# A change to a kernel

A Trainium2 kernel in Tile for eight cores. Each change is traced through the code before it is run; then its result is given, and at the end why.

## The inputs

From the reference program:

~~~python
D_MODEL = 1024
BATCH = 1
SEQ = 1024
DEPTH = 1
N_MIXERS = 2
CHUNK = 64
NORM_EPS = 1e-6
ML_HEADS = 4
ML_QK_DIM = D_MODEL // (2 * ML_HEADS)
ML_V_DIM = D_MODEL // ML_HEADS
ML_QK_WIDTH = ML_HEADS * ML_QK_DIM
ML_V_WIDTH = ML_HEADS * ML_V_DIM
ML_PROJ = 2 * ML_QK_WIDTH + 2 * ML_V_WIDTH + 2 * ML_HEADS
ML_GATE_CAP = 15.0
GDN_K_HEADS = 8
GDN_V_HEADS = 16
GDN_HEAD_DIM = 128
GDN_KEY_WIDTH = GDN_K_HEADS * GDN_HEAD_DIM
GDN_VAL_WIDTH = GDN_V_HEADS * GDN_HEAD_DIM
GDN_CONV_DIM = 2 * GDN_KEY_WIDTH + GDN_VAL_WIDTH
GDN_CONV_WIDTH = 4
GDN_PROJ = GDN_CONV_DIM + GDN_VAL_WIDTH + 2 * GDN_V_HEADS
D_FF = ((8 * D_MODEL + 3 * 256 - 1) // (3 * 256)) * 256
N_ML_LAYERS = (DEPTH + N_MIXERS - 1) // N_MIXERS
N_GDN_LAYERS = DEPTH // N_MIXERS
kernel_name = 'hybrid_mlstm_gdn_adaln_block'
_drawn_inputs = setup_float32
def setup_float32(seed: int = 0) -> dict:
    key = jax.random.key(0)
    ks = jax.random.split(key, 20)
    f32 = jnp.float32
    def nrm(k, shape, scale):
        return jax.random.normal(k, shape, f32) * scale
    x = nrm(ks[0], (BATCH, SEQ, D_MODEL), 1.0)
    c = nrm(ks[1], (BATCH, D_MODEL), 1.0)
    ada_w = nrm(ks[2], (DEPTH, D_MODEL, 6 * D_MODEL), 0.5 * D_MODEL ** -0.5)
    ada_b = nrm(ks[3], (DEPTH, 6 * D_MODEL), 0.02)
    ml_w_in = nrm(ks[4], (N_ML_LAYERS, D_MODEL, ML_PROJ), D_MODEL ** -0.5)
    i_bias = nrm(ks[5], (N_ML_LAYERS, ML_HEADS), 0.1)
    f_bias = jnp.linspace(3.0, 6.0, ML_HEADS, dtype=f32)[None, :] + nrm(ks[6], (N_ML_LAYERS, ML_HEADS), 0.1)
    ml_b_if = jnp.concatenate([i_bias, f_bias], axis=-1)
    ml_norm_w = 1.0 + nrm(ks[7], (N_ML_LAYERS, ML_V_WIDTH), 0.02)
    ml_w_out = nrm(ks[8], (N_ML_LAYERS, ML_V_WIDTH, D_MODEL), ML_V_WIDTH ** -0.5)
    gdn_w_in = nrm(ks[9], (N_GDN_LAYERS, D_MODEL, GDN_PROJ), D_MODEL ** -0.5)
    gdn_conv_w = nrm(ks[10], (N_GDN_LAYERS, GDN_CONV_WIDTH, GDN_CONV_DIM), GDN_CONV_WIDTH ** -0.5)
    gdn_a_log = jnp.log(jax.random.uniform(ks[11], (N_GDN_LAYERS, GDN_V_HEADS), f32, 1.0, 16.0))
    dt = jnp.exp(jax.random.uniform(ks[12], (N_GDN_LAYERS, GDN_V_HEADS), f32,
                                    math.log(1e-3), math.log(1e-1)))
    gdn_dt_bias = dt + jnp.log(-jnp.expm1(-dt))
    gdn_norm_w = 1.0 + nrm(ks[13], (N_GDN_LAYERS, GDN_HEAD_DIM), 0.02)
    gdn_w_out = nrm(ks[14], (N_GDN_LAYERS, GDN_VAL_WIDTH, D_MODEL), GDN_VAL_WIDTH ** -0.5)
    ffn_w_gate_up = nrm(ks[15], (DEPTH, D_MODEL, 2 * D_FF), D_MODEL ** -0.5)
    ffn_w_down = nrm(ks[16], (DEPTH, D_FF, D_MODEL), D_FF ** -0.5)
    final_norm_w = 1.0 + nrm(ks[17], (D_MODEL,), 0.02)
    return {'x': x, 'c': c, 'ada_w': ada_w, 'ada_b': ada_b,
            'ml_w_in': ml_w_in, 'ml_b_if': ml_b_if, 'ml_norm_w': ml_norm_w, 'ml_w_out': ml_w_out,
            'gdn_w_in': gdn_w_in, 'gdn_conv_w': gdn_conv_w, 'gdn_a_log': gdn_a_log,
            'gdn_dt_bias': gdn_dt_bias, 'gdn_norm_w': gdn_norm_w, 'gdn_w_out': gdn_w_out,
            'ffn_w_gate_up': ffn_w_gate_up, 'ffn_w_down': ffn_w_down, 'final_norm_w': final_norm_w}
def setup_float32(seed=0):
    import zlib
    import numpy as np
    out = dict(_drawn_inputs(seed))
    spreads = {}
    factors = {}
    for name, (base, spread) in spreads.items():
        noise = np.random.default_rng([zlib.crc32(name.encode()), seed]).standard_normal(out[name].shape)
        drawn = base * np.exp(spread * noise) if base else spread * noise
        out[name] = jnp.asarray(drawn.astype(out[name].dtype))
    for name, factor in factors.items():
        out[name] = (out[name] * factor).astype(out[name].dtype)
    return out
def setup_inputs():
    return {k: jnp.asarray(v).astype(jnp.bfloat16) for k, v in setup_float32(0).items()}
~~~

## The kernel

This version passes the check below. Lines that stand in the diff are not repeated here, as marked.

~~~python
import concourse.bass as bass
import concourse.tile as tile
from concourse import mybir
from concourse.libnrt import PhysicalAddress, get_dma_mask_from_physical, logical_to_physical_core_id
from concourse.masks import make_identity, make_upper_triangular
from concourse.kernels.custom_comms.mesh import tile_mesh_allgather_device, tile_mesh_alltoall_device
from concourse.kernels.custom_comms.operand import DstId, remote_transfer
AF = mybir.ActivationFunctionType
OP = mybir.AluOpType
F32 = mybir.dt.float32
BF = mybir.dt.bfloat16
AX = mybir.AxisListType
ALL = ("core_a", "core_b", "hbm")
GROUPS = [list(range(8))]
P = 128
KT = 8
EPS = 1e-6
FF = 2816
FH = FF // 2
NJ = FH // P
EARLY = ("ada", "wq", "wk", "wv", "M", "cmg", "qT", "kT", "Ed", "v_sb", "so", "zeros", "xn", "wg")
def input_shard_spec():
    return {
        "ada_w": (None, ALL, None),
        "c": (None, ALL),
    }
def route(arm, rank):
    lg = arm.logical % 128
    src = arm.pa.phys
    dst = logical_to_physical_core_id(lg - lg % 8 + rank, arm.node_id_4 & 1, trn_type="TRN2")
    pa = PhysicalAddress.from_phys(dst)
    mask = get_dma_mask_from_physical(src, dst)
    return DstId(rid=pa.rid, pnc=pa.pnc), mask
def after(tc, ins, other, sync=True):
# ... lines 35 to 43 stand in the diff
            after(self.tc, load, one, sync=False)
        if self.load is not None:
            after(self.tc, load, self.load, sync=False)
        self.load, self.since = load, []
# ... lines 48 to 58 stand in the diff
    def __call__(self, out, in_, hold=None):
        ins = self.tc.nc.sync.dma_start(out, in_)
        if self.last is not None:
            after(self.tc, ins, self.last, sync=False)
        if hold is not None:
            after(self.tc, ins, hold)
        self.last = ins
        return ins
def kernel(tc, ins, outs):
    nc = tc.nc
# ... lines 69 to 80 stand in the diff
            return (pool or (early if name in EARLY or name.startswith("pt") or name.startswith("hT") else const)).tile(
                shape, dt, name=name)
        ada = T_([P, 6144], BF, "ada")
        ccol = T_([P, 1], BF, "ccol")
        load(ada[:, 0:2048], ins["ada_w"][0][:, 0:2048])
        nc.scalar.dma_start(ccol[:], ins["c"].rearrange("o p -> p o"))
        pid = nc.sync.partition_id()
        hd = pid // 2
        fh = (pid % 2) * FH
        xown = T_([P, 1024], BF, "xown")
        load(xown[:], x[bass.ds(pid * 128, 128), :])
        wg = T_([P, KT, 8], BF, "wg")
        nc.scalar.dma_start(wg[:], w_in[:, :, 3072:3080])
        adab = T_([56, P], BF, "adab")
        load(adab[0:48, :], ins["ada_b"][0].rearrange("(c p) -> c p", p=P))
# ... lines 96 to 106 stand in the diff
            else:
# ... lines 108 to 172 stand in the diff
                                   scale=sc1[:, k:k + 1])
# ... lines 174 to 180 stand in the diff
            incs = [cc.remote_dma_broadcast_einops(hT[c][:].rearrange("p r k t -> p r (k t)"),
                                                   hc[c][:].rearrange("p k t -> p (k t)"),
                                                   remote_sem=cc.sems[c], repeat="R p f -> S p R f")
# ... lines 184 to 234 stand in the diff
        wgu = T_([P, KT, 2, FH], BF, "wgu")
        wd = T_([P, NJ, 1024], BF, "wd")
        load(wv[:, :, 0:128], w_in[:, :, bass.ds(pid * 128 + 1024, 128)], gcol_done)
        load(wv[:, :, 128:256], w_in[:, :, bass.ds(pid * 128 + 2048, 128)])
        load(ada[:, 2048:4096], ins["ada_w"][0][:, 2048:4096])
        load(ada[:, 4096:6144], ins["ada_w"][0][:, 4096:6144])
        wosrc = ins["ml_w_out"][0].rearrange("(k p) n -> p k n", p=P)
        gsrc = ins["ffn_w_gate_up"][0].rearrange("(k p) (g n) -> p k g n", p=P, g=2)
        dsrc = ins["ffn_w_down"][0]
        for q in range(4):
            load(wout[:, 2 * q:2 * q + 2, :], wosrc[:, 2 * q:2 * q + 2, :])
        load(fnw[:], ins["final_norm_w"][:].partition_broadcast(P))
        bulk = []
        for j0, w in ((0, 6 * P), (6 * P, 5 * P)):
            for k in range(KT):
                bulk.append((wgu[:, k, :, j0:j0 + w], gsrc[:, k, :, bass.ds(fh + j0, w)]))
        for j in range(NJ):
            bulk.append((wd[:, j, :], dsrc[bass.ds(fh + j * P, P), :]))
        def load_bulk(n, hold=None):
# ... lines 254 to 292 stand in the diff
        M = T_([P, 1024], F32, "M")
        cmg = T_([P, 8, P], F32, "cmg")
        nc.gpsimd.tensor_tensor(cmg[:, 0:4, :], cmask[:].unsqueeze(1).to_broadcast([P, 4, P]),
# ... lines 296 to 307 stand in the diff
        def scores(hf, js):
            for j in js:
# ... lines 310 to 441 stand in the diff
            with tc.collective(replica_groups=GROUPS, shared_outs=[d for d, _ in moves], sems=len(moves),
                               alternate_barrier_sems=True) as cc:
                for arm in tc.SwitchCoreId([mybir.EngineType.Pool], n=128):
                    to, mask = route(arm, arm.logical % 8 ^ 1)
                    assert mask == 0xFFFF
                    for q, (dst, src) in enumerate(moves):
                        cc.remote_dma_fused([remote_transfer(dst_ids=[to], dma_engine_mask=mask,
                                                             remote_sem=cc.sems[q].sem, src=src, dst=dst)])
                for q, (dst, _) in enumerate(moves):
                    cc.wait_inc(cc.sems[q], 16, acquire=[dst])
        to_partner([(h2T[c][:, 1, :, :], h2T[c][:, 0, :, :]) for c in range(2)])
        actT = T_([P, NJ, 256], BF, "actT", late)
        pgs = {}
        def gate_up(j, part):
# ... lines 456 to 467 stand in the diff
                    pgs[j] = psa.tile([P, 2, 256], F32, name="pg", tag="a")
                gate_up(j, part)
        for j in range(3):
            prod = product(j)
        load_bulk(NJ, prod)
        gate_row(grow[1], ms2[:, 24:32], "g2")
        for j in range(3, NJ):
            pgs[j] = psa.tile([P, 2, 256], F32, name="pg", tag="a")
            gate_up(j, slice(0, 2))
            product(j)
        act.table("natural_log_exp_and_others")
# ... lines 479 to 511 stand in the diff
        finish(1)
# ... lines 513 to 522 stand in the diff
        with tc.collective(replica_groups=GROUPS, shared_outs=[og[:]], sems=14, alternate_barrier_sems=True) as cc:
            for arm in tc.SwitchCoreId([mybir.EngineType.Pool], n=256):
                rank = arm.logical % 8
                if rank:
                    to, mask = route(arm, 0)
                    assert bin(mask).count("1") == (16 if rank < 4 else 8)
                    for h in range(2):
                        cc.remote_dma_fused([remote_transfer(dst_ids=[to], dma_engine_mask=mask,
                                                             remote_sem=cc.sems[7 * h + rank - 1].sem,
                                                             src=of[:, h, :], dst=og[:, rank - 1, h, :])])
                else:
                    cc.wait_entry_barrier(synchronizes=[og[:]])
                    for q in range(14):
                        r, h = q % 7, q // 7
                        cc.wait_inc(cc.sems[q], 16 if r < 3 else 8, acquire=[og[:, r, h, :]])
# ... lines 538 to 542 stand in the diff
~~~

## The check

Each version is built for the chip and then run in the instruction-level simulator with its race detector on. The run must end, and the outputs must be finite and agree with the reference within bounds. A version can fail by a data race, a semaphore race, a deadlock, NaN or inf, wrong values, a read of memory that it has not written, or a refusal by the build. The simulator fills memory that was never written with NaN and refuses most reads of bytes that still belong to an earlier tile. Tile gives a tile its slot at its first write; tiles of one tag take their slots in the order in which the code first writes them, while other ready work may be reordered; a deadlock over slots is found when the kernel is built.

## Change 1, to the kernel above

~~~diff
--- before.py
+++ after.py
@@ -35,9 +35,21 @@
     cls = mybir.DependencyClass.Sync if sync else mybir.DependencyClass.NoSync
     tc.add_manual_dep(ins.ins, other.ins.name, mybir.DependencyInfo(cls, mybir.DependencyReason.DATA),
                       reason="order")
-class Scalar:
+class Ordered:
+    def __init__(self, tc, eng):
+        self.tc, self.eng, self.ordered, self.last = tc, eng, False, None
+    def _run(self, ins):
+        if self.ordered and self.last is not None:
+            after(self.tc, ins, self.last, sync=False)
+        self.last = ins
+        return ins
+    def __getattr__(self, name):
+        fn = getattr(self.eng, name)
+        return lambda *a, **k: self._run(fn(*a, **k))
+class Scalar(Ordered):
     def __init__(self, tc):
-        self.tc, self.eng, self.load, self.since = tc, tc.nc.scalar, None, []
+        super().__init__(tc, tc.nc.scalar)
+        self.load, self.since = None, []
     def table(self, name):
         load = self.eng.preload_act_table_set(name)
         for one in self.since:
@@ -48,11 +60,7 @@
     def _run(self, ins):
         after(self.tc, ins, self.load, sync=False)
         self.since.append(ins)
-        return ins
-    def activation(self, *a, **k):
-        return self._run(self.eng.activation(*a, **k))
-    def copy(self, *a, **k):
-        return self._run(self.eng.copy(*a, **k))
+        return super()._run(ins)
 class Loads:
     def __init__(self, tc):
         self.tc, self.last = tc, None
@@ -69,12 +77,15 @@
     out = outs[0]
     x = ins["x"][0]
     act = Scalar(tc)
+    ve = Ordered(tc, nc.vector)
+    pe = Ordered(tc, nc.tensor)
     load = Loads(tc)
     w_in = ins["ml_w_in"][0].rearrange("(k p) n -> p k n", p=P)
     with tc.tile_pool(name="const", bufs=1) as const, \
          tc.tile_pool(name="work", bufs=2) as work, \
          tc.psum_pool(name="psa", bufs=4) as psa, \
-         tc.psum_pool(name="psw", bufs=2) as psw:
+         tc.tile_pool(name="ework", bufs=4) as ework, \
+         tc.psum_pool(name="psw", bufs=4) as psw:
         early_cm = tc.tile_pool(name="early", bufs=1)
         early = early_cm.__enter__()
         def T_(shape, dt, name, pool=None):
@@ -96,11 +107,14 @@
         load(adab[48:56, :], ins["ml_norm_w"][0].rearrange("(c p) -> c p", p=P))
         bif = T_([P, 8], BF, "bif")
         load(bif[:], ins["ml_b_if"][:].partition_broadcast(P))
+        wq = T_([P, KT, P], BF, "wq")
+        wk = T_([P, KT, P], BF, "wk")
+        load(wq[:], w_in[:, :, bass.ds(hd * 128, 128)])
         idb = T_([P, P], BF, "idb")
         make_identity(nc, idb[:])
         act.table("natural_log_exp_and_others")
         epsc = T_([P, 1], F32, "epsc")
-        nc.vector.memset(epsc[:], EPS)
+        ve.memset(epsc[:], EPS)
         def rsqrt(o, i, bias=None):
             if bias is None:
                 act.activation(o, i, AF.Ln)
@@ -108,65 +122,62 @@
                 act.activation(o, i, AF.Ln, bias=bias)
             act.activation(o, o, AF.Exp, scale=-0.5)
         cc_ = T_([P, 1], F32, "cc_")
-        nc.vector.tensor_scalar(cc_[:], ccol[:], -1.0, 80.0, OP.mult, OP.min)
+        ve.tensor_scalar(cc_[:], ccol[:], -1.0, 80.0, OP.mult, OP.min)
         ce = T_([P, 1], F32, "ce")
         act.activation(ce[:], cc_[:], AF.Exp)
-        nc.vector.tensor_scalar(ce[:], ce[:], 1.0, None, OP.add)
-        nc.vector.reciprocal(ce[:], ce[:])
+        ve.tensor_scalar(ce[:], ce[:], 1.0, None, OP.add)
+        ve.reciprocal(ce[:], ce[:])
         cact = T_([P, 1], BF, "cact")
-        nc.vector.tensor_tensor(cact[:], ccol[:], ce[:], OP.mult)
+        ve.tensor_tensor(cact[:], ccol[:], ce[:], OP.mult)
         def mod_part(lo, hi):
             n = hi - lo
             mps = psa.tile([P, n], F32, name=f"mps{lo}", tag="a")
             for q in range(n):
-                nc.tensor.matmul(mps[:, q:q + 1], ada[:, (lo + q) * P:(lo + q + 1) * P], cact[:],
+                pe.matmul(mps[:, q:q + 1], ada[:, (lo + q) * P:(lo + q + 1) * P], cact[:],
                                  start=True, stop=True)
             mp = T_([P, n], F32, f"mp{lo}")
-            mp_done = nc.vector.tensor_copy(mp[:], mps[:])
+            mp_done = ve.tensor_copy(mp[:], mps[:])
             mod_part.last = mp_done
             mall = T_([P, 8, n], F32, f"mall{lo}")
             tile_mesh_allgather_device(tc, mall[:], mp[:], "R p f -> S p R f", replica_groups=GROUPS)
             return mall
         def mod_sum(mall, lo, hi):
             ms = T_([P, hi - lo], F32, f"ms{lo}")
-            nc.vector.tensor_reduce(ms[:], mall[:].rearrange("p r f -> p f r"), AX.X, OP.add)
-            nc.vector.tensor_tensor(ms[:], ms[:], bcol[:, lo:hi], OP.add)
+            ve.tensor_reduce(ms[:], mall[:].rearrange("p r f -> p f r"), AX.X, OP.add)
+            ve.tensor_tensor(ms[:], ms[:], bcol[:, lo:hi], OP.add)
             return ms
         mall1 = mod_part(0, 16)
-        wq = T_([P, KT, P], BF, "wq")
-        wk = T_([P, KT, P], BF, "wk")
-        load(wq[:], w_in[:, :, bass.ds(hd * 128, 128)], mod_part.last)
-        load(wk[:], w_in[:, :, bass.ds(hd * 128 + 512, 128)])
+        load(wk[:], w_in[:, :, bass.ds(hd * 128 + 512, 128)], mod_part.last)
         bps = psa.tile([P, 56], BF, name="bps", tag="a")
-        nc.tensor.transpose(bps[:], adab[:], idb[:56, :56])
+        pe.transpose(bps[:], adab[:], idb[:56, :56])
         bcol = T_([P, 56], F32, "bcol")
-        nc.vector.tensor_copy(bcol[:], bps[:])
+        ve.tensor_copy(bcol[:], bps[:])
         sq = work.tile([P, 1024], BF, name="sq")
         r1 = T_([P, 1], F32, "r1")
         act.activation(sq[:], xown[:], AF.Square, scale=1.0 / 32.0, accum_out=r1[:])
         rsqrt(r1[:], r1[:], epsc[:])
         xn = T_([P, 1024], BF, "xn")
-        nc.vector.tensor_scalar(xn[:], xown[:], r1[:], None, OP.mult)
+        ve.tensor_scalar(xn[:], xown[:], r1[:], None, OP.mult)
         tps = [psa.tile([P, 4, P], BF, name=f"tp{c}", tag="a") for c in range(2)]
         for q in range(KT):
             k = (0, 2, 1, 3)[q // 2] * 2 + q % 2
-            nc.tensor.transpose(tps[k // 2 % 2][:, k // 4 * 2 + k % 2, :], xn[:, k * P:(k + 1) * P], idb[:])
+            pe.transpose(tps[k // 2 % 2][:, k // 4 * 2 + k % 2, :], xn[:, k * P:(k + 1) * P], idb[:])
         def warm(n, src):
             junk = psa.tile([P, 256], F32, name="junk", tag="a")
             for _ in range(n):
-                nc.tensor.matmul(junk[:, 0:src.free_size()], idb[:], src, start=True, stop=True)
+                pe.matmul(junk[:, 0:src.free_size()], idb[:], src, start=True, stop=True)
         warm(14, xn[:, 0:256])
         ms1 = mod_sum(mall1, 0, 16)
         sh1 = ms1[:, 0:8]
         sc1 = T_([P, 8], F32, "sc1")
-        nc.vector.tensor_scalar(sc1[:], ms1[:, 8:16], 1.0, None, OP.add)
+        ve.tensor_scalar(sc1[:], ms1[:, 8:16], 1.0, None, OP.add)
         hc = [T_([P, 2, P], BF, f"hc{c}") for c in range(4)]
         hT = [T_([P, 8, 2, P], BF, f"hT{c}") for c in range(4)]
         for c in range(4):
             for k2 in range(2):
                 k = 2 * c + k2
                 if c % 2 == 0:
-                    nc.vector.tensor_scalar(hc[c][:, k2, :], tps[0][:, c + k2, :], sc1[:, k:k + 1], sh1[:, k:k + 1],
+                    ve.tensor_scalar(hc[c][:, k2, :], tps[0][:, c + k2, :], sc1[:, k:k + 1], sh1[:, k:k + 1],
                                             OP.mult, OP.add)
                 else:
                     act.activation(hc[c][:, k2, :], tps[1][:, c - 1 + k2, :], AF.Identity, bias=sh1[:, k:k + 1],
@@ -174,7 +185,7 @@
         triu = T_([P, P], F32, "triu")
         make_upper_triangular(nc, triu[:])
         onesf = T_([P, P], F32, "onesf")
-        nc.vector.memset(onesf[:], 1.0)
+        ve.memset(onesf[:], 1.0)
         mg = T_([P, 8, 3], F32, "mg")
         ga = T_([P, 8, 3], F32, "ga")
         with tc.collective(replica_groups=GROUPS, shared_outs=[t[:] for t in hT] + [ga[:]], sems=5) as cc:
@@ -184,51 +195,50 @@
                     for c in range(4)]
             for c in range(4):
                 cc.wait_inc(cc.sems[c], incs[c], acquire=[hT[c][:]])
-            qp = psw.tile([P, 1024], F32, name="qp", tag="w")
-            kp = psw.tile([P, 1024], F32, name="kp", tag="w")
+            qp = [psw.tile([P, 512], F32, name="qp", tag="w") for _ in range(2)]
+            kp = [psw.tile([P, 512], F32, name="kp", tag="w") for _ in range(2)]
             def project(ks):
                 for k in ks:
                     for w, ps in ((wq, qp), (wk, kp)):
                         for hf in range(2):
-                            mm = nc.tensor.matmul(ps[:, hf * 512:(hf + 1) * 512], w[:, k, :],
+                            mm = pe.matmul(ps[hf][:], w[:, k, :],
                                                   hT[k // 2][:, 4 * hf:4 * hf + 4, k % 2, :],
                                                   start=(k == 0), stop=(k == KT - 1))
                 return mm
             gp = psa.tile([P, 8], F32, name="gp", tag="a")
             for k in range(KT):
-                nc.tensor.matmul(gp[:], hc[k // 2][:, k % 2, :], wg[:, k, :], start=(k == 0), stop=(k == KT - 1))
+                pe.matmul(gp[:], hc[k // 2][:, k % 2, :], wg[:, k, :], start=(k == 0), stop=(k == KT - 1))
             z = T_([P, 8], F32, "z")
-            nc.vector.tensor_tensor(z[:], gp[:], bif[:], OP.add)
-            nc.vector.tensor_scalar(z[:], z[:], 2.0 / 15.0, 80.0, OP.mult, OP.min)
+            ve.tensor_tensor(z[:], gp[:], bif[:], OP.add)
+            ve.tensor_scalar(z[:], z[:], 2.0 / 15.0, 80.0, OP.mult, OP.min)
             act.activation(z[:], z[:], AF.Exp)
-            nc.vector.tensor_scalar(z[:], z[:], 1.0, None, OP.add)
-            nc.vector.reciprocal(z[:], z[:])
-            nc.vector.tensor_scalar(z[:], z[:], -30.0, 15.0, OP.mult, OP.add)
+            ve.tensor_scalar(z[:], z[:], 1.0, None, OP.add)
+            ve.reciprocal(z[:], z[:])
+            ve.tensor_scalar(z[:], z[:], -30.0, 15.0, OP.mult, OP.add)
             L = T_([P, 4], F32, "L")
             act.activation(L[:], z[:, 4:8], AF.Exp, scale=-1.0)
             act.activation(L[:], L[:], AF.Ln, bias=1.0)
-            qk_first = project((0, 1))
+            pe.ordered = True
+            project((0, 1))
             lp = psa.tile([P, 2, 4], F32, name="lp", tag="a")
-            mm = nc.tensor.matmul(lp[:, 0, :], triu[:], L[:], start=True, stop=True)
-            after(tc, mm, qk_first, sync=False)
-            nc.tensor.matmul(lp[:, 1, :], onesf[:], L[:], start=True, stop=True)
+            pe.matmul(lp[:, 0, :], triu[:], L[:], start=True, stop=True)
+            pe.matmul(lp[:, 1, :], onesf[:], L[:], start=True, stop=True)
             mgv = mg[:].rearrange("p (h i) c -> p h i c", i=2)
             for i in range(2):
-                nc.vector.tensor_copy(mgv[:, :, i, 1], lp[:, 0, :])
-                nc.vector.tensor_copy(mgv[:, :, i, 2], lp[:, 1, :])
-                mg_done = nc.vector.tensor_tensor(mgv[:, :, i, 0], z[:, 0:4], mgv[:, :, i, 1], OP.add)
+                ve.tensor_copy(mgv[:, :, i, 1], lp[:, 0, :])
+                ve.tensor_copy(mgv[:, :, i, 2], lp[:, 1, :])
+                mg_done = ve.tensor_tensor(mgv[:, :, i, 0], z[:, 0:4], mgv[:, :, i, 1], OP.add)
             ig = cc.remote_dma_broadcast_einops(ga[:], mg[:], remote_sem=cc.sems[4], rearrange="R p S t -> S p R t")
             cc.wait_inc(cc.sems[4], ig, acquire=[ga[:]])
-            project(range(2, KT))
         zeros = T_([P, 512], F32, "zeros")
         nc.gpsimd.memset(zeros[:], 0.0)
         off = T_([P, 9], F32, "off")
-        nc.vector.memset(off[:, 0:1], 0.0)
-        nc.vector.tensor_tensor_scan(off[:, 1:9], zeros[:, 0:8], ga[:, :, 2], 0.0, OP.add, OP.add)
+        ve.memset(off[:, 0:1], 0.0)
+        ve.tensor_tensor_scan(off[:, 1:9], zeros[:, 0:8], ga[:, :, 2], 0.0, OP.add, OP.add)
         gcol = T_([P, 8], F32, "gcol")
-        gcol_done = nc.vector.tensor_tensor(gcol[:], ga[:, :, 0], off[:, 0:8], OP.add)
+        gcol_done = ve.tensor_tensor(gcol[:], ga[:, :, 0], off[:, 0:8], OP.add)
         em = T_([P, 8], F32, "em")
-        nc.vector.tensor_tensor(em[:], ga[:, :, 1], off[:, 0:8], OP.add)
+        ve.tensor_tensor(em[:], ga[:, :, 1], off[:, 0:8], OP.add)
         wv = T_([P, KT, 256], BF, "wv")
         wout = T_([P, KT, 1024], BF, "wout")
         fnw = T_([P, 1024], BF, "fnw")
@@ -254,39 +264,31 @@
             for q in range(n):
                 load(*bulk.pop(0), hold if q == 0 else None)
         load_bulk(6)
-        qT = T_([P, 1024], BF, "qT")
-        kT = T_([P, 1024], BF, "kT")
-        for hf in range(2):
-            sl = slice(hf * 512, (hf + 1) * 512)
-            act.activation(qT[:, sl], qp[:, sl], AF.Copy, scale=128.0 ** -0.5)
-            after(tc, nc.vector.tensor_copy(kT[:, sl], kp[:, sl]), gcol_done, sync=False)
         v_sb = T_([P, 8, 129], BF, "v_sb")
         nc.gpsimd.memset(v_sb[:, :, 128:129], 1.0)
         so = T_([P, 8, P], BF, "so")
-        s_last = [None]
         def vo(b2):
             ps = psa.tile([P, 2, 256], F32, name="vps", tag="a")
             for i in range(2):
                 b = 2 * b2 + i
                 for k in range(KT):
-                    mm = nc.tensor.matmul(ps[:, i, :], hT[k // 2][:, b, k % 2, :], wv[:, k, :],
-                                          start=(k == 0), stop=(k == KT - 1))
-                    if b == 0 and k == 0:
-                        after(tc, mm, s_last[0], sync=False)
-            nc.vector.tensor_copy(v_sb[:, 2 * b2:2 * b2 + 2, 0:128], ps[:, :, 0:128])
+                    pe.matmul(ps[:, i, :], hT[k // 2][:, b, k % 2, :], wv[:, k, :],
+                              start=(k == 0), stop=(k == KT - 1))
+            ve.tensor_copy(v_sb[:, 2 * b2:2 * b2 + 2, 0:128], ps[:, :, 0:128])
             act.activation(so[:, 2 * b2:2 * b2 + 2, :], ps[:, :, 128:256], AF.Tanh, scale=0.5)
-        act.table("exp_and_others")
         cmask = T_([P, P], F32, "cmask")
         nc.gpsimd.memset(cmask[:], 0.0)
         nc.gpsimd.affine_select(out=cmask[:], in_=cmask[:], compare_op=OP.is_ge, fill=1e30,
                                 base=0, pattern=[[1, P]], channel_multiplier=-1)
         idf = T_([P, P], F32, "idf")
         make_identity(nc, idf[:])
+        project(range(2, 6))
+        ve.ordered = act.ordered = True
         grs = []
         for hf in range(2):
             gr = psa.tile([P, 512], F32, name="gr", tag="a")
             for b in range(4):
-                gr_last = nc.tensor.matmul(gr[:, b * P:(b + 1) * P],
+                pe.matmul(gr[:, b * P:(b + 1) * P],
                                            gcol[:, 4 * hf + b:4 * hf + b + 1].to_broadcast([P, P]), idf[:],
                                            start=True, stop=True)
             grs.append(gr)
@@ -296,12 +298,25 @@
                                 gcol[:, 0:4].unsqueeze(2).to_broadcast([P, 4, P]), OP.subtract)
         nc.gpsimd.tensor_tensor(cmg[:, 4:8, :], cmask[:].unsqueeze(1).to_broadcast([P, 4, P]),
                                 gcol[:, 4:8].unsqueeze(2).to_broadcast([P, 4, P]), OP.subtract)
-        nc.vector.tensor_tensor_scan(M[:, 0:512], zeros[:], grs[0][:], 0.0, OP.max, OP.max)
-        nc.vector.tensor_tensor_scan(M[:, 512:1024], zeros[:], grs[1][:], M[:, 511:512], OP.max, OP.max)
+        project(range(6, 8))
+        mi = T_([P, 8, P], F32, "mi")
         for hf in range(2):
             hs = slice(4 * hf, 4 * hf + 4)
-            nc.vector.tensor_tensor(cmg[:, hs, :], cmg[:, hs, :],
-                                    M[:, hf * 512:(hf + 1) * 512].rearrange("p (a b) -> p a b", a=4), OP.add)
+            Mh = M[:, hf * 512:(hf + 1) * 512]
+            ve.tensor_tensor_scan(Mh, zeros[:], grs[hf][:], M[:, 511:512] if hf else 0.0, OP.max, OP.max)
+            Mh = Mh.rearrange("p (a b) -> p a b", a=4)
+            ve.tensor_tensor(cmg[:, hs, :], cmg[:, hs, :], Mh, OP.add)
+            nc.gpsimd.tensor_tensor(mi[:, hs, :], Mh, idf[:].unsqueeze(1).to_broadcast([P, 4, P]), OP.mult)
+        act.table("exp_and_others")
+        qT = T_([P, 1024], BF, "qT")
+        kT = T_([P, 1024], BF, "kT")
+        for hf in range(2):
+            sl = slice(hf * 512, (hf + 1) * 512)
+            act.activation(qT[:, sl], qp[hf][:], AF.Copy, scale=128.0 ** -0.5)
+            if hf:
+                act.copy(kT[:, sl], kp[hf][:])
+            else:
+                ve.tensor_copy(kT[:, sl], kp[hf][:])
         y = T_([P, 8, 130], BF, "y")
         yss = y[:].rearrange("p a b -> p (a b)").bitcast(F32).rearrange("p (a b) -> p a b", a=8)
         pts = {}
@@ -310,132 +325,136 @@
                 t0 = max(j * P, hf * 512)
                 w = (hf + 1) * 512 - t0
                 sps = psa.tile([P, 512], F32, name="sps", tag="a")
-                s_last[0] = nc.tensor.matmul(sps[:, 0:w], kT[:, j * P:(j + 1) * P], qT[:, t0:t0 + w], start=True, stop=True)
+                pe.matmul(sps[:, 0:w], kT[:, j * P:(j + 1) * P], qT[:, t0:t0 + w], start=True, stop=True)
                 pt = T_([P, 512], BF, f"pt{hf}_{j}")
                 pts[hf, j] = (pt, t0)
                 dd = 0
                 if j >= 4 * hf:
-                    nc.vector.tensor_tensor(pt[:, 0:P], sps[:, 0:P], Ed[:, j, :], OP.mult)
+                    ve.tensor_tensor(pt[:, 0:P], sps[:, 0:P], Ed[:, j, :], OP.mult)
                     dd = P
                 if w > dd:
-                    E = work.tile([P, 512], BF, name="E")
+                    E = ework.tile([P, 512], BF, name="E")
                     act.activation(E[:, dd:w], M[:, t0 + dd:t0 + w], AF.Exp, bias=gcol[:, j:j + 1], scale=-1.0)
-                    nc.vector.tensor_tensor(pt[:, dd:w], sps[:, dd:w], E[:, dd:w], OP.mult)
+                    ve.tensor_tensor(pt[:, dd:w], sps[:, dd:w], E[:, dd:w], OP.mult)
         Ed = T_([P, 8, P], BF, "Ed")
-        def values(hf):
-            nd = psw.tile([P, 4, 256], F32, name="nd", tag="w")
-            hs = slice(hf * 4, hf * 4 + 4)
-            for ti in range(4):
-                tt = hf * 4 + ti
+        dda = T_([P, 8], F32, "dda")
+        def values(tts):
+            hf, n = tts[0] // 4, len(tts)
+            nd = psw.tile([P, n, 256], F32, name="nd", tag="w")
+            hs = slice(tts[0], tts[0] + n)
+            for ti, tt in enumerate(tts):
                 for j in range(tt + 1):
                     pt, t0 = pts[hf, j]
                     o = tt * P - t0
-                    nc.tensor.matmul(nd[:, ti, 0:129], pt[:, o:o + P], v_sb[:, j, :], start=(j == 0), stop=(j == tt))
+                    pe.matmul(nd[:, ti, 0:129], pt[:, o:o + P], v_sb[:, j, :], start=(j == 0), stop=(j == tt))
+            den = nd[:, :, 128]
+            dd = dda[:, hs]
+            ve.scalar_tensor_tensor(dd, den, -1.0, em[:, hs], OP.mult, OP.max)
+            ve.tensor_tensor(dd, dd, den, OP.max)
+            ve.scalar_tensor_tensor(y[:, hs, 0:128], so[:, hs, :], 1.0, nd[:, :, 0:128], OP.add, OP.mult)
+            for ti, tt in enumerate(tts):
                 sqh = work.tile([P, P], BF, name="sqh")
-                act.activation(sqh[:], nd[:, ti, 0:128], AF.Square, scale=1.0 / 16.0,
-                                     accum_out=yss[:, tt, 64:65])
-            den = nd[:, :, 128]
-            dd = work.tile([P, 4], F32, name="dd")
-            nc.vector.scalar_tensor_tensor(dd[:], den, -1.0, em[:, hs], OP.mult, OP.max)
-            nc.vector.tensor_tensor(dd[:], dd[:], den, OP.max)
-            d2 = work.tile([P, 4], F32, name="d2")
-            nc.vector.scalar_tensor_tensor(d2[:], dd[:], 0.5 * EPS, dd[:], OP.mult, OP.mult)
-            nc.vector.scalar_tensor_tensor(y[:, hs, 0:128], so[:, hs, :], 1.0, nd[:, :, 0:128], OP.add, OP.mult)
-            nc.vector.tensor_tensor(yss[:, hs, 64], yss[:, hs, 64], d2[:], OP.add)
+                act.activation(sqh[:], nd[:, ti, 0:128], AF.Square, scale=1.0 / 16.0, accum_out=yss[:, tt, 64:65])
         act.activation(Ed[:, 0:4, :], cmg[:, 0:4, :], AF.Exp, scale=-1.0)
+        vo(0)
         scores(0, range(4))
-        vo(0)
+        vo(1)
         act.activation(Ed[:, 4:8, :], cmg[:, 4:8, :], AF.Exp, scale=-1.0)
         scores(1, range(0, 2))
-        vo(1)
+        mcol = T_([P, 8], F32, "mcol")
+        ve.tensor_reduce(mcol[:], mi[:], AX.X, OP.add)
+        ve.tensor_tensor(em[:], em[:], mcol[:], OP.subtract)
+        act.activation(em[:], em[:], AF.Exp)
+        values((0, 1))
+        vo(2)
         mall2 = mod_part(16, 48)
         scores(1, range(2, 4))
-        vo(2)
+        values((2, 3))
         scores(1, range(4, 6))
         vo(3)
         scores(1, range(6, 8))
-        mcp = psa.tile([P, 8], F32, name="mcp", tag="a")
-        for b in range(8):
-            nc.tensor.matmul(mcp[:, b:b + 1], M[0:1, b * P:(b + 1) * P], onesf[0:1, 0:1], start=True, stop=True)
-        nc.vector.tensor_tensor(em[:], em[:], mcp[:], OP.subtract)
-        act.activation(em[:], em[:], AF.Exp)
-        values(0)
         ms2 = mod_sum(mall2, 16, 48)
         sh2 = ms2[:, 8:16]
         sc2 = T_([P, 8], F32, "sc2")
-        nc.vector.tensor_scalar(sc2[:], ms2[:, 16:24], 1.0, None, OP.add)
+        ve.tensor_scalar(sc2[:], ms2[:, 16:24], 1.0, None, OP.add)
         grow = [T_([P, 1024], BF, "g1row"), T_([P, 1024], BF, "g2row")]
         def gate_row(t, col, nm):
             gb = T_([P, 8], BF, nm + "b")
-            nc.vector.tensor_copy(gb[:], col)
+            ve.tensor_copy(gb[:], col)
             for hf in range(2):
                 ps = psa.tile([P, 512], F32, name="gps", tag="a")
                 for k in range(4):
-                    nc.tensor.matmul(ps[:, k * P:(k + 1) * P], gb[:, 4 * hf + k:4 * hf + k + 1].to_broadcast([P, P]),
-                                     idb[:], start=True, stop=True)
+                    pe.matmul(ps[:, k * P:(k + 1) * P], gb[:, 4 * hf + k:4 * hf + k + 1].to_broadcast([P, P]),
+                              idb[:], start=True, stop=True)
                 act.copy(t[:, hf * 512:(hf + 1) * 512], ps[:])
         gate_row(grow[0], ms2[:, 0:8], "g1")
-        values(1)
+        values((4, 5))
+        values((6,))
+        values((7,))
+        ve.scalar_tensor_tensor(dda[:], dda[:], 0.5 * EPS, dda[:], OP.mult, OP.mult)
+        ve.tensor_tensor(yss[:, :, 64], yss[:, :, 64], dda[:], OP.add)
+        warm(30, pts[1, 0][0][:, 0:256])
         early_cm.__exit__(None, None, None)
         late_cm = tc.tile_pool(name="late", bufs=1)
         late = late_cm.__enter__()
         yr = T_([P, 8, 130], BF, "yr")
+        ve.ordered = act.ordered = pe.ordered = False
         yrf = yr[:].rearrange("p a b -> p (a b)").bitcast(F32)
         tile_mesh_alltoall_device(tc, yrf.rearrange("p (a b) -> p a b", a=8), yss, "R p S t -> S p R t",
                                   replica_groups=GROUPS)
         act.table("natural_log_exp_and_others")
-        warm(16, y[:, 6:8, 0:128])
         rs = T_([P, 4], F32, "rs")
         ssv = yrf.rearrange("p (h i b) -> p h i b", h=4, i=2)
-        rs_add = nc.vector.tensor_tensor(rs[:], ssv[:, :, 0, 64], ssv[:, :, 1, 64], OP.add)
+        rs_add = ve.tensor_tensor(rs[:], ssv[:, :, 0, 64], ssv[:, :, 1, 64], OP.add)
         load_bulk(10, rs_add)
         rsqrt(rs[:], rs[:])
         yn = T_([P, 8, P], BF, "yn")
         for h in range(4):
             hs = slice(2 * h, 2 * h + 2)
-            if h % 2:
+            if h == 3:
                 act.activation(yn[:, hs, :], yr[:, hs, 0:128], AF.Copy, scale=rs[:, h:h + 1])
             else:
-                nc.vector.tensor_scalar(yn[:, hs, :], yr[:, hs, 0:128], rs[:, h:h + 1], None, OP.mult)
-        ytp = psa.tile([P, 8, P], BF, name="ytp", tag="a")
+                ve.tensor_scalar(yn[:, hs, :], yr[:, hs, 0:128], rs[:, h:h + 1], None, OP.mult)
+        nwh = T_([P, 8], F32, "nwh")
+        ve.tensor_scalar(nwh[:], bcol[:, 48:56], 0.5, None, OP.mult)
+        ytp = [psa.tile([P, n, P], BF, name="ytp", tag="a") for n in (5, 3)]
+        ynT = [T_([P, n, P], BF, f"ynT{n}") for n in (5, 3)]
         for k in range(KT):
-            nc.tensor.transpose(ytp[:, k, :], yn[:, k, :], idb[:])
-        nwh = T_([P, 8], F32, "nwh")
-        nc.vector.tensor_scalar(nwh[:], bcol[:, 48:56], 0.5, None, OP.mult)
-        ynT = T_([P, 8, P], BF, "ynT")
-        nc.vector.tensor_tensor(ynT[:, 0:4, :], ytp[:, 0:4, :], nwh[:, 0:4].unsqueeze(2).to_broadcast([P, 4, P]), OP.mult)
-        nc.vector.tensor_tensor(ynT[:, 4:8, :], ytp[:, 4:8, :], nwh[:, 4:8].unsqueeze(2).to_broadcast([P, 4, P]), OP.mult)
-        ops = psw.tile([P, 1024], F32, name="ops", tag="w")
+            pe.transpose(ytp[k // 5][:, k % 5, :], yn[:, k, :], idb[:])
+        ve.tensor_tensor(ynT[0][:], ytp[0][:], nwh[:, 0:5].unsqueeze(2).to_broadcast([P, 5, P]), OP.mult)
+        for k in range(5, KT):
+            act.activation(ynT[1][:, k - 5, :], ytp[1][:, k - 5, :], AF.Copy, scale=nwh[:, k:k + 1])
         x1 = T_([P, 1024], F32, "x1")
         s2 = T_([P, 4], F32, "s2")
         for nq in range(4):
             sl = slice(nq * 256, (nq + 1) * 256)
+            ops = psw.tile([P, 256], F32, name="ops", tag="w")
             for k in range(KT):
-                last_out = nc.tensor.matmul(ops[:, sl], ynT[:, k, :], wout[:, k, sl], start=(k == 0), stop=(k == KT - 1))
-            nc.vector.tensor_tensor(x1[:, sl], ops[:, sl], grow[0][:, sl], OP.mult)
-            nc.vector.tensor_tensor(x1[:, sl], x1[:, sl], xown[:, sl], OP.add)
+                pe.matmul(ops[:], ynT[k // 5][:, k % 5, :], wout[:, k, sl], start=(k == 0), stop=(k == KT - 1))
+            ve.tensor_tensor(x1[:, sl], ops[:], grow[0][:, sl], OP.mult)
+            ve.tensor_tensor(x1[:, sl], x1[:, sl], xown[:, sl], OP.add)
             sq = work.tile([P, 256], BF, name="sq2")
             act.activation(sq[:], x1[:, sl], AF.Square, scale=1.0 / 32.0, accum_out=s2[:, nq:nq + 1])
         xb = T_([P, 256], BF, "xb")
-        nc.vector.tensor_copy(xb[:], x1[:, 512:768])
+        ve.tensor_copy(xb[:], x1[:, 512:768])
         warm(10, xb[:])
         r2 = T_([P, 1], F32, "r2")
-        nc.vector.tensor_reduce(r2[:], s2[:], AX.X, OP.add)
+        ve.tensor_reduce(r2[:], s2[:], AX.X, OP.add)
         rsqrt(r2[:], r2[:], epsc[:])
         act.table("silu_and_others")
         h2 = T_([P, 1024], BF, "h2")
         for nh in range(2):
             sl = slice(nh * 512, (nh + 1) * 512)
-            nc.vector.tensor_scalar(h2[:, sl], x1[:, sl], r2[:], None, OP.mult)
+            ve.tensor_scalar(h2[:, sl], x1[:, sl], r2[:], None, OP.mult)
         h2T = [T_([P, 2, 4, P], BF, f"h2T{c}") for c in range(2)]
         tps = [psa.tile([P, 4, P], BF, name=f"tq{c}", tag="a") for c in range(2)]
         for q in range(KT):
             k = q // 2 + q % 2 * 4
-            nc.tensor.transpose(tps[k // 4][:, k % 4, :], h2[:, k * P:(k + 1) * P], idb[:])
+            pe.transpose(tps[k // 4][:, k % 4, :], h2[:, k * P:(k + 1) * P], idb[:])
         for k in range(KT):
             o = h2T[k // 4][:, 0, k % 4, :]
             if k < 4:
-                ev = nc.vector.tensor_scalar(o, tps[0][:, k, :], sc2[:, k:k + 1], sh2[:, k:k + 1], OP.mult, OP.add)
+                ev = ve.tensor_scalar(o, tps[0][:, k, :], sc2[:, k:k + 1], sh2[:, k:k + 1], OP.mult, OP.add)
             else:
                 act.activation(o, tps[1][:, k - 4, :], AF.Identity, bias=sh2[:, k:k + 1], scale=sc2[:, k:k + 1])
         def to_partner(moves):
@@ -456,12 +475,12 @@
             cs = slice(part.start * P, part.stop * P)
             for g in range(2):
                 for k in range(KT):
-                    nc.tensor.matmul(pgs[j][:, g, cs], wgu[:, k, g, j * P:(j + 1) * P], h2T[k // 4][:, part, k % 4, :],
+                    pe.matmul(pgs[j][:, g, cs], wgu[:, k, g, j * P:(j + 1) * P], h2T[k // 4][:, part, k % 4, :],
                                      start=(k == 0), stop=(k == KT - 1))
         def product(j):
             sg_ = work.tile([P, 256], F32, name="sg_")
             act.activation(sg_[:], pgs[j][:, 0, :], AF.Silu)
-            return nc.vector.tensor_tensor(actT[:, j, :], sg_[:], pgs[j][:, 1, :], OP.mult)
+            return ve.tensor_tensor(actT[:, j, :], sg_[:], pgs[j][:, 1, :], OP.mult)
         for part in (slice(0, 1), slice(1, 2)):
             for j in range(3):
                 if part.start == 0:
@@ -479,33 +498,33 @@
         part = T_([P, 2, 512], BF, "part", late)
         rpart = T_([P, 2, 512], BF, "rpart", late)
         for j in range(NJ):
-            nc.vector.tensor_tensor(wd[:, j, :], wd[:, j, :], grow[1][:], OP.mult)
+            ve.tensor_tensor(wd[:, j, :], wd[:, j, :], grow[1][:], OP.mult)
         def down(dp, tok, sl, stop):
             for j in range(NJ):
-                nc.tensor.matmul(dp, actT[:, j, tok * P:(tok + 1) * P], wd[:, j, sl], start=(j == 0),
+                pe.matmul(dp, actT[:, j, tok * P:(tok + 1) * P], wd[:, j, sl], start=(j == 0),
                                  stop=stop and j == NJ - 1)
         halves = [slice(0, 512), slice(512, 1024)]
         pd = [psa.tile([P, 512], F32, name="pd", tag="a") for _ in halves]
         for nh, sl in enumerate(halves):
             down(pd[nh][:], 1, sl, True)
             if nh == 0:
-                nc.vector.tensor_copy(part[:, 0, :], pd[nh][:])
+                ve.tensor_copy(part[:, 0, :], pd[nh][:])
             else:
                 act.copy(part[:, 1, :], pd[nh][:])
         to_partner([(rpart[:, nh, :], part[:, nh, :]) for nh in range(2)])
         xr = T_([P, 2, 512], BF, "xr", late)
         for nh in range(2):
-            nc.vector.tensor_tensor(xr[:, nh, :], x1[:, halves[nh]], rpart[:, nh, :], OP.add)
+            ve.tensor_tensor(xr[:, nh, :], x1[:, halves[nh]], rpart[:, nh, :], OP.add)
         s3 = T_([P, 3], F32, "s3")
         zf = T_([P, 1024], F32, "zf", late)
         chunks = ((0, 512), (512, 768), (768, 1024))
         dqs = [psa.tile([P, hi - lo], F32, name="dq", tag="a") for lo, hi in chunks]
         def finish(q):
             lo, hi = chunks[q]
-            nc.tensor.matmul(dqs[q][:], idb[:], xr[:].rearrange("p h n -> p (h n)")[:, lo:hi], start=False, stop=True)
+            pe.matmul(dqs[q][:], idb[:], xr[:].rearrange("p h n -> p (h n)")[:, lo:hi], start=False, stop=True)
             sq = work.tile([P, 512], BF, name="sq3")
             act.activation(sq[:, 0:hi - lo], dqs[q][:], AF.Square, scale=1.0 / 32.0, accum_out=s3[:, q:q + 1])
-            nc.vector.tensor_tensor(zf[:, lo:hi], dqs[q][:], fnw[:, lo:hi], OP.mult)
+            ve.tensor_tensor(zf[:, lo:hi], dqs[q][:], fnw[:, lo:hi], OP.mult)
         down(dqs[0][:], 0, slice(*chunks[0]), False)
         down(dqs[1][:], 0, slice(*chunks[1]), False)
         finish(0)
@@ -513,10 +532,10 @@
         down(dqs[2][:], 0, slice(*chunks[2]), False)
         finish(2)
         r3 = T_([P, 1], F32, "r3")
-        nc.vector.tensor_reduce(r3[:], s3[:], AX.X, OP.add)
+        ve.tensor_reduce(r3[:], s3[:], AX.X, OP.add)
         rsqrt(r3[:], r3[:], epsc[:])
         of = T_([P, 2, 512], BF, "of", late)
-        nc.vector.tensor_scalar(of[:, 0, :], zf[:, 0:512], r3[:], None, OP.mult)
+        ve.tensor_scalar(of[:, 0, :], zf[:, 0:512], r3[:], None, OP.mult)
         act.activation(of[:, 1, :], zf[:, 512:1024], AF.Copy, scale=r3[:])
         og = T_([P, 7, 2, 512], BF, "og", late)
         nc.gpsimd.memset(og[:], 0.0)
@@ -538,5 +557,5 @@
         for h in range(2):
             for r in range(8):
                 src = og[:, r - 1, h, :] if r else of[:, h, :]
-                nc.sync.dma_start(out[0, r * P:(r + 1) * P, h * 512:(h + 1) * 512], src)
+                (nc.sync if r % 2 == 0 else nc.scalar).dma_start(out[0, r * P:(r + 1) * P, h * 512:(h + 1) * 512], src)
         late_cm.__exit__(None, None, None)
~~~

### Trace

1. Hunks in order.
- `Ordered` is a new proxy that chains NoSync edges on one engine. `Scalar` inherits from it.
- `ve`, `pe` and pool `ework` (bufs=4) are added. `psw` goes from bufs=2 to 4.
- The `wq` load moves ahead of `mod_part`. The `wk` load takes over the hold.
- `qp`/`kp` become two one-bank tiles each. `pe.ordered = True` is set before `project((0, 1))`. The rest of `project` leaves the collective and is split 2..5 and 6..7.
- The `act.table("exp_and_others")`, `qT` and `kT` code moves after the scans. `kT`'s second half goes to ScalarE. GpSimd writes `mi`.
- `E` moves to `ework`. `values` takes lists of row blocks, and `dda` replaces `dd`/`d2`. `mcol` replaces `mcp`. `vo`/`scores`/`values` are reordered.
- The warm-up source becomes `pts[1, 0]`.
- `ytp`/`ynT` split 5+3, with ScalarE evacuating the three. `ops` becomes four tiles.
- Output DMAs alternate between sync and scalar.

2. Proxy. Does `act.activation` still resolve and carry its table edge? `__getattr__` fires only for missing names, so `table` stays the method and `activation`/`copy` go to `self._run`. That dispatches to `Scalar._run`, which appends to `since` and then calls `super()._run`. `self.load` is set to None after `super().__init__`, and the first table call precedes the first activation. `ordered` and `last` are plain attributes. Resolved.

3. PSUM space. `psa` has 4 slots of one bank. The largest `psw` tile is `[P, 512]` F32 or `[P, 2, 256]` F32, 2048 bytes, so four slots take 4 banks. The total is 8 of 8. It fits exactly, as 4 + 2×2 did before.

4. SBUF space, in bytes per partition, with 32-byte rounding.
- const: `wgu` 45056, `wd` 22528, `wout` 16384, `x1` 4096, `h2T` 4096, `mi` 4096, the two gate rows 4096, `y`+`yr` 4160, `xown`, `fnw`, `hc`, `yn`, `ynT` and `h2` at 2048 each (12288), `mall` 1536, `triu`/`onesf`/`cmask`/`idf` 2048, `xb` 512, `adab`+`idb` 512, and small tiles about 1700. The sum is about 123008.
- early: `ada` 12288, `hT` 16384, twelve `pt` 12288, `wq`+`wk`+`wv` 8192, `M`+`cmg` 8192, `qT`+`kT`+`Ed` 6144, `v_sb` 2080, `so`+`zeros`+`xn` 6144, `wg` 128. The sum is 71840.
- work: `sq` 4096, `sqh` 512, `sq2` 1024, `sg_` 2048, `sq3` 2048, which is 9728. `ework` is 4096.
- The total is 208672. The Trainium skill's SBUF page gives about 208 KiB usable, so about 4 KB remain. The late pool is smaller than early. This is tight but inside, as far as the printed allocations show.

5. `project` and accumulation. Can one start flag clear another group's bits? With k=0 the writes go to `qp[0]`, `qp[1]`, `kp[0]`, `kp[1]`, each in its own bank, and `start` is true only there. At k=7 `stop` closes them. The calls cover 0,1 / 2..5 / 6,7, so every k occurs once. The `hT` reads after the collective follow `cc.wait_inc(... acquire=[hT[c][:]])`. In `nd` the two blocks share a bank but run one after the other: block 0 is complete before block 1's start clears bits, not data. No lost sum there.

6. Slots and the three ordered queues: can the chains close a cycle? Edges always point to an earlier call on the same engine. Tag "a" runs lp, gr0, gr1, vps0, sps 0..3, vps1 and so on. vps1 needs an earlier sps freed, whose readers are the ordered `pt` products. The E for each product is issued on ScalarE in the same code order. The fifth `E` needs the first one's VectorE multiply, also earlier in code. `Ed[:, 0:4]` precedes `vo(0)`'s Tanh in code and needs `cmg`, finished before the `kT` copy. Tag "w": `nd` for (0,1) needs a `qp` released by the `qT` copy, well before. All chains agree with code order, so no cycle forms among them.

7. Collectives inside the chains. Could `mod_sum(mall2)` block on something later? Its sender reads `mp16`, produced by ordered PE and VectorE work earlier in code. The `ada` loads sit on the sync chain behind `wv`, held only by `gcol_done`. `load_bulk(6)` has no hold and `load_bulk(10, rs_add)` is later. `lp` still follows `project((0, 1))`, as the old explicit edge required. Nothing waits backwards.

8. `mi` and `mcol`. `gr` broadcasts `gcol` over all partitions, so every row of `M` is equal. `mi[p, b, i] = M[p, 128b+i] * idf[p, i]`, and the X sum gives M[p, 128b+p]. The old transpose matmul gave M[0, 128b+p], the same value. `idf` and `M` are SBUF, so GpSimd may read both. `M` is finite, so the zero products are zero.

9. `values` coverage. (0,1) needs `v_sb` 0..1 from `vo(0)` and `pts[0, 0..1]` from `scores(0)`. (2,3) needs `vo(1)`. (4,5), (6,), (7,) follow all `scores(1)` and `vo(3)`. `hf = tts[0] // 4` gives 0,0,1,1,1. All eight columns of `dda` are written before the final `scalar_tensor_tensor`, and all eight `yss[:, tt, 64:65]` before the add. The value is still 0.5·EPS·dd² plus the square sum. `em` is exponentiated before the first `values`. Each VectorE instruction has one PSUM input, as the Trainium skill's PSUM page requires.

10. Does the `warm` source hold unwritten bytes? For hf=1, j=0: t0=512, w=512, dd=0, so all 512 columns are written. It is read before `early_cm.__exit__`, and the PE read is a tracked access of `pt1_0`. Closed.

11. Activation tables. `act.table("exp_and_others")` depends on every activation in `since`, including the Ln for `L`. All later ones (Copy, Exp, Tanh, Square) hang on the new load. `em`'s Exp is now also after it, and the set holds exp and tanh.

12. Tail. k=0..4 maps to tile 0, and k=5..7 to tile 1 index 0..2. `nwh` is written before both readers, and `scale=nwh[:, k:k + 1]` is a per-partition operand. ScalarE reads bf16 PSUM, legal at element alignment. `ops` writes 256 columns per slot, read at the same `sl` of `grow[0]` and `x1`. Removed names (`last_out`, `s_last`, `qk_first`, `gr_last`, `mcp`) have no printed reader left. Output DMAs write disjoint blocks of `out`, and each reads finished `og`/`of`. ScalarE may issue DMAs.

13. Weighing: no fault was followed to failure. The riskiest new access is `values((0, 1))`, placed amid `scores(1, ...)`. The order `vo(0)`, `scores(0, range(4))`, then `em`'s Exp closes it. The residual risk is the SBUF total, about 4 KB under the limit, and the long ordered chains. The forecast is that the version passes.

Verdict before the run: it passes the check (chance of passing: 80 in 100).

### Result

The version passed the check.

## Why change 1 passed

A near version deadlocked:

~~~text
concourse.bass_interp.DeadlockException: Deadlock detected!
Tile dd_649 (needed by I-650, InstTensorScalarPtr from kernel.py::48) is waiting for a slot of tag 'dd' (without tag= or offset=, a tile's tag is its name) of pool 'work' (bufs=2); all of that tag's slots are held by dd_473, dd_563.
If the tiles on a line above must be live at the same time, raise bufs= for their tag or give some of them another tag.
Core 0, ins I-651, InstTensorTensor from kernel.py::48 deadlocked waiting for instruction I-650, InstTensorScalarPtr from kernel.py::48 to complete in instruction I-651
[cut]
~~~

From that version to this one:

~~~diff
--- before.py
+++ after.py
@@ -338,4 +338,5 @@
                     ve.tensor_tensor(pt[:, dd:w], sps[:, dd:w], E[:, dd:w], OP.mult)
         Ed = T_([P, 8, P], BF, "Ed")
+        dda = T_([P, 8], F32, "dda")
         def values(tts):
             hf, n = tts[0] // 4, len(tts)
@@ -348,5 +349,5 @@
                     pe.matmul(nd[:, ti, 0:129], pt[:, o:o + P], v_sb[:, j, :], start=(j == 0), stop=(j == tt))
             den = nd[:, :, 128]
-            dd = work.tile([P, 2], F32, name="dd")[:, 0:n]
+            dd = dda[:, hs]
             ve.scalar_tensor_tensor(dd, den, -1.0, em[:, hs], OP.mult, OP.max)
             ve.tensor_tensor(dd, dd, den, OP.max)
@@ -355,6 +356,4 @@
                 sqh = work.tile([P, P], BF, name="sqh")
                 act.activation(sqh[:], nd[:, ti, 0:128], AF.Square, scale=1.0 / 16.0, accum_out=yss[:, tt, 64:65])
-            ve.scalar_tensor_tensor(dd, dd, 0.5 * EPS, dd, OP.mult, OP.mult)
-            return lambda: ve.tensor_tensor(yss[:, hs, 64], yss[:, hs, 64], dd, OP.add)
         act.activation(Ed[:, 0:4, :], cmg[:, 0:4, :], AF.Exp, scale=-1.0)
         vo(0)
@@ -367,9 +366,9 @@
         ve.tensor_tensor(em[:], em[:], mcol[:], OP.subtract)
         act.activation(em[:], em[:], AF.Exp)
-        ends = [values((0, 1))]
+        values((0, 1))
         vo(2)
         mall2 = mod_part(16, 48)
         scores(1, range(2, 4))
-        ends.append(values((2, 3)))
+        values((2, 3))
         scores(1, range(4, 6))
         vo(3)
@@ -390,9 +389,9 @@
                 act.copy(t[:, hf * 512:(hf + 1) * 512], ps[:])
         gate_row(grow[0], ms2[:, 0:8], "g1")
-        ends.append(values((4, 5)))
-        ends.append(values((6,)))
-        ends.append(values((7,)))
-        for end in ends:
-            end()
+        values((4, 5))
+        values((6,))
+        values((7,))
+        ve.scalar_tensor_tensor(dda[:], dda[:], 0.5 * EPS, dda[:], OP.mult, OP.mult)
+        ve.tensor_tensor(yss[:, :, 64], yss[:, :, 64], dda[:], OP.add)
         warm(30, pts[1, 0][0][:, 0:256])
         early_cm.__exit__(None, None, None)
~~~

The place most easily broken is the scratch that carries the denominators from `values` to the epsilon term. `values` now runs five times, for `(0, 1)`, `(2, 3)`, `(4, 5)`, `(6,)` and `(7,)`, and that term is added to `yss` only after the last call, so all five results live together.

`dda = T_([P, 8], F32, "dda")` is one tile, allocated once, and `dd = dda[:, hs]` gives each call its own columns. No call needs a new slot for its denominators; only `nd` and `sqh` still take slots per call.

The near version took `work.tile([P, 2], F32, name="dd")` in each call, and the returned lambda read it later in `end()`. Pool `work` has `bufs=2`, so tag `dd` has two slots. The message says `dd_649` waits for a slot while `dd_473` and `dd_563` hold both, and that I-651 waits for I-650. These are likely the third call's `scalar_tensor_tensor` and `tensor_tensor`. With `ve.ordered` True, the freeing adds are chained behind I-650 on VectorE, and I-650 waits for them.

The deciding rule is in the message: a tag's live tiles may not exceed its `bufs`. The code's `after(...)` chain rules out issuing the adds earlier. The kernel before the change also used a two-slot `dd`, but called `values` twice and read it to its end inside each call. How the passing version behaves on a chip is not run.

The trace in hindsight. The forecast was right. Step 9 comes nearest: it finds that all eight `dda` columns are written before the final `scalar_tensor_tensor`. That proves the values, but not that five results can be held. Step 6 walks the slots of tags "a" and "w" and of `E`, and never asks about the scratch in `values`, the place where the near version stopped.

Step 4 is false in "small tiles about 1700": the printed ones come to 736 for twenty-three 32-byte tiles plus 864 for the larger ones, 1600, which is what its sum of 123008 already uses. The total of 208672 and the spare of about 4 KB then stand.

The pass settles the space doubt and the doubt over the ordered chains of step 13, for the build and simulator. Step 4's total rests on printed allocations only.

To carry over. When a helper is split into more calls on an engine whose instructions are chained in code order, and each call leaves a scratch tile for a later pass, count the tiles alive at once against that tag's `bufs`. Here, five pending results fitted one tile by columns but not two slots.
